# A change to a kernel

A Trainium2 kernel in Tile. Each change is traced through the code before it is run; then its result is given, and at the end why.

## The inputs

From the reference program:

~~~python
D_MODEL = 1024
BATCH = 1
SEQ = 256
DEPTH = 1
MIX_WIDTH = D_MODEL
ATT_HEADS = 8
ATT_HEAD_DIM = 64
ATT_W = ATT_HEADS * ATT_HEAD_DIM
ROPE_DIM = ATT_HEAD_DIM // 4
ROPE_THETA = 500000.0
MOBA_BLOCK = 256
MOBA_TOPK = 3
Q_BLOCK = 64
MLSTM_HEADS = 4
MLSTM_QK_DIM = 64
MLSTM_V_DIM = 128
ML_QK_W = MLSTM_HEADS * MLSTM_QK_DIM
ML_V_W = MLSTM_HEADS * MLSTM_V_DIM
MLSTM_CHUNK = 64
D_FF = 4 * D_MODEL
EPS = 1e-6
IN_SPLITS = (ATT_W, ATT_W, ATT_W, ML_QK_W, ML_QK_W, ML_V_W, ML_V_W, MLSTM_HEADS, MLSTM_HEADS)
IN_WIDTH = 3 * ATT_W + 2 * ML_QK_W + 2 * ML_V_W + 2 * MLSTM_HEADS
DEPTH_2 = 2
ATTN_HEADS = 4
HEAD_DIM = 64
ATTN_W = ATTN_HEADS * 2 * HEAD_DIM
ROT_DIM = HEAD_DIM // 4
Q_BLOCK_2 = 128
CONV_W = 512
CONV_K = 31
D_FF_2 = ((int(math.ceil(8 * D_MODEL / 3)) + 255) // 256) * 256
N_BRANCH = 2
Q_OFF = 0
K_OFF = Q_OFF + ATTN_W
V_OFF = K_OFF + ATTN_W
C_OFF = V_OFF + ATTN_W
G_OFF = C_OFF + 2 * CONV_W
N_IN = G_OFF + N_BRANCH * D_MODEL
N_MOD = 6
def setup_inputs(seed=0):
    out = dict(first_inputs(seed))
    for name, value in second_inputs(seed + 1).items():
        if name != "x":
            out[name + "_2"] = value
    return out
def setup_inputs(seed=0):
    import zlib
    import numpy as np
    out = dict(_drawn_inputs(seed))
    spreads = {}
    factors = {'b_igate': 28.357,
     'g_mlstm_out': 3.505,
     'g_mix_post': 3.405,
     'g_mlp_pre': 4.018,
     'g_mlp_post': 4.231,
     'ada_b_2': 3.423,
     'norm1_g_2': 8.0,
     'lambda_q1_2': 6.925,
     'lambda_k1_2': 5.012,
     'subln_g_2': 38.71,
     'dw_conv_b_2': 25.402,
     'conv_ln_g_2': 45.947,
     'conv_ln_b_2': 43.769,
     'norm2_g_2': 8.0,
     'final_g_2': 32.152,
     'lambda_q2_2': 2.698}
    for name, (base, spread) in spreads.items():
        noise = np.random.default_rng([zlib.crc32(name.encode()), seed]).standard_normal(out[name].shape)
        drawn = base * np.exp(spread * noise) if base else spread * noise
        out[name] = __import__('jax').numpy.asarray(drawn.astype(out[name].dtype))
    for name, factor in factors.items():
        out[name] = (out[name] * factor).astype(out[name].dtype)
    return out
~~~

## The kernel

This version passes the check below. Parts that the changes do not touch are left out, as marked.

~~~python
import math
from collections import deque
from contextlib import ExitStack
import numpy as np
import concourse.bass as bass
import concourse.tile as tile
from concourse import mybir
from concourse._compat import with_exitstack
FT = mybir.dt.float32
FR = mybir.dt.float32r
I32 = mybir.dt.int32
AF = mybir.ActivationFunctionType
OP = mybir.AluOpType
PSUM = bass.MemoryType.PSUM
D = 1024
S = 256
KC = D // 128
NL = 2
FF1 = 4096
# ... lines 20 to 26 stand in the diff
POOL = 0.75
QKV_TAPS, QKV_POOL = 6, 1.0
GATE_TAPS, GATE_POOL = 4, 1.0
LN_POOL = 0.75
ADA = ((6, 10, 2), (22, 43, 19), (64, 69, 1), (80, 104, 22), (138, 151, 4))
LAG = 3
PRE1, PRE2 = 3, 2
UPC, GAC = (3, 1), (3, 2)
# ... lines 35 to 41 stand in the diff
RED, ROWD = 5, 8
ATT = (0, 1, 2, 4, 5, 6, 7)
COLS1 = dict(aq=(0, 512), ak=(512, 512), av=(1024, 512), mq=(1536, 256), mk=(1792, 256), mv=(2048, 512),
             mo=(2560, 512))
ORDER1 = ("av", "mq", "mk", "mv", "mo")
LAM0 = [0.8 - 0.6 * math.exp(-0.3 * l) for l in range(NL)]
@with_exitstack
def tile_hybrid_then_diff(ctx: ExitStack, tc: tile.TileContext, I, out: bass.AP):
    nc = tc.nc
    V, A, G, T = nc.vector, nc.scalar, nc.gpsimd, nc.tensor
    cst = ctx.enter_context(tc.tile_pool(name="cst", bufs=1))
    wp = ctx.enter_context(tc.tile_pool(name="wp", bufs=1))
    sb = ctx.enter_context(tc.tile_pool(name="sb", bufs=1))
    pp = ctx.enter_context(tc.tile_pool(name="pp", bufs=1, space=PSUM))
    ctx.enter_context(tc.manual_schedule())
    def acc_tile():
        return pp.tile([128, 512], FT, name="bank", bufs=8)
    ps_tile = acc_tile
    def sc_tile():
        return sb.tile([128, 512], FT, name="sc", bufs=3)
    def st_tile():
        return sb.tile([128, 8], FT, name="st", bufs=12)
    def xn_tile(shape=(128, 1024)):
        return sb.tile(list(shape), FT, name="xn", bufs=2)
    def row_tile(src, off=0, n=1024, name="row"):
        t = sb.tile([128, 1024], FT, name=name)
        nc.sync.dma_start(t[:, :n], bass.AP(tensor=src.tensor, offset=src.offset + off, ap=[[0, 128], [1, n]]))
        return t
    plan = []
    def w_rows(w, r0, tag):
        plan.append((tag, w[r0:r0 + 256, :].rearrange("(k p) n -> p k n", p=128), "r"))
    def w_cols(w, c0, n, tag, part=None, kind="k"):
        v = w[:, c0:c0 + n].rearrange("(k p) n -> p k n", p=128)
        plan.append((tag, v if part is None else v[:, 4 * part:4 * part + 4, :], kind))
# ... lines 76 to 82 left out
    def ada_units(layer):
        aw = I["ada_w_2"][layer]
# ... lines 85 to 101 left out
    w1 = I["w_in"][0]
    def plan_block1():
# ... lines 104 to 110 left out
        for r in range(4):
            w_rows(I["w_out"][0], r * 256, "out1")
        up = I["w_up"][0]
# ... lines 114 to 116 left out
        plan_ffn(FF1 // 256, PRE1, ((up, 0, "up"),), (I["w_down"][0], "down"))
    def plan_layer(l):
        w = I["w_in_2"][l]
# ... lines 120 to 124 left out
        for j in range(2):
            w_cols(I["w_attn_o_2"][l], j * 512, 512, "ao", kind="c")
        for j in range(2):
            w_cols(I["w_conv_o_2"][l], j * 512, 512, "co", kind="c")
        for r in range(4):
            w_rows(I["w_out_2"][l], r * 256, "out2")
        wf = I["w_ffn_in_2"][l]
        w_pair((wf, 0, "fg"), (wf, FF2, "fu"))
        plan_ffn(FF2 // 256, PRE2, ((wf, 0, "fg"), (wf, FF2, "fu")), (I["w_ffn_out_2"][l], "fo"))
# ... lines 134 to 138 left out
    for u, i in zip((u for l in range(NL) for u in ada_units(l)), slots, strict=True):
        at.setdefault(i, []).append(u)
    main = list(plan)
    plan.clear()
    for i, u in enumerate(main):
        plan.append(u)
# ... lines 145 to 150 stand in the diff
    def issue_dma():
        if state["dma"] >= 2 * len(plan):
            return
        j, h = divmod(state["dma"], 2)
        tag, v, kind = plan[j]
        a, b = v.shape[1:]
        v = v[:, :, h * (b // 2):(h + 1) * (b // 2)] if kind == "c" else v[:, h * (a // 2):(h + 1) * (a // 2), :]
        r = wp.tile([128, 1024], FT, name="raw", bufs=RB)[:, 0:v.shape[1] * v.shape[2]]
        r = r.rearrange("p (a b) -> p a b", a=v.shape[1])
        nc.sync.dma_start(r, v)
        raws[j, h] = r
        state["dma"] += 1
    def split(r, shape):
        n = shape[0] * shape[1]
        hi = wp.tile([128, 1024], FR, name="whi", bufs=HB)
        lo = wp.tile([128, 1024], FR, name="wlo", bufs=HB)
        hi = hi[:, :n].rearrange("p (a b) -> p a b", a=shape[0])
        lo = lo[:, :n].rearrange("p (a b) -> p a b", a=shape[0])
        A.activation(hi, r, AF.Copy)
        rot["n"] += rot["pool"]
        if rot["n"] >= 1.0:
            rot["n"] -= 1.0
            G.tensor_sub(lo, r, hi.bitcast(FT))
# ... lines 174 to 176 left out
    def do_step():
        j, h = divmod(state["step"], 2)
        tag, v, kind = plan[j]
        r = raws.pop((j, h))
        if kind == "a":
            ada_step(tag, r, h)
        else:
            halves[state["made"]] = split(r, (r.shape[1], r.shape[2]))
            labels.append(tag)
# ... lines 186 to 191 stand in the diff
            if plan[state["step"] // 2][2] != "a" and (
                    state["made"] >= min(state["done"] + HB - rot["slack"], rot["cap"])):
                break
            do_step()
    def take(tag):
# ... lines 197 to 199 left out
        return halves.pop(i)
    pend = deque()
    chain = deque()
    fills = deque()
    fills2 = deque()
    bg = deque()
    delayed = []
    rate = dict(bg=4)
    def later(n, fn):
        delayed.append([n, fn])
    def step_gen(q):
        while q:
# ... lines 212 to 214 left out
            except StopIteration:
                q.popleft()
# ... lines 217 to 219 left out
    def tick():
# ... lines 221 to 226 left out
        step_gen(fills2)
        if not rot["busy"]:
            step_gen(folds)
        pump()
        for _ in range(rate["bg"]):
# ... lines 232 to 238 left out
    def mm3(o, lh, ll, rh, rl, start, stop):
        T.matmul(o, lh, rh, start=start, stop=False)
        T.matmul(o, lh, rl, start=False, stop=False)
        T.matmul(o, ll, rh, start=False, stop=stop)
    def mm_tok(o, xT, k, t, w, kk, cs, start, stop):
        ts = slice(t * 128, t * 128 + 128)
        mm3(o, xT[:, 0, k, ts], xT[:, 1, k, ts], w[0][:, kk, cs], w[1][:, kk, cs], start, stop)
    def mm_half(o, xT, k0, kn, t, w, cs, start, stop):
        ts = slice(t * 128, t * 128 + 128)
        for kk in range(kn):
            for a in range(2):
                T.matmul(o, xT[:, a, k0 + kk, ts], w[0][:, kk, cs], start=start and kk == a == 0, stop=False)
# ... lines 251 to 264 left out
    def pair(*tags):
# ... lines 266 to 300 left out
        ps = ps_tile().rearrange("p (c t) -> p c t", c=2)
# ... lines 302 to 322 left out
    def b4_half(tag, xT, after):
        ps = ps_tile().rearrange("p (c t) -> p c t", c=2)
        w = take(tag)
        for c in range(2):
            for k in range(4):
                mm_col(ps[:, c, :], xT, k, w, k, slice(c * 128, c * 128 + 128), k == 0, k == 3)
        after(ps)
        done()
    def r_half(tag, xT, k, acc, start, stop):
        w = take(tag)
        for t in range(2):
            for n in range(2):
                mm_tok(acc[t][n], xT, k, t, w, 0, slice(n * 512, n * 512 + 512), start, stop)
        done()
    def r_tail(tag, srcs, acc, fin, cap, need=None, last=False):
        rot["slack"] = 0
        pump()
        ws = [take(tag) for _ in srcs]
        rot["cap"] = state["taken"] + cap
        def mm(t, n, i):
            mm_tok(acc[t][n], srcs[i][0], srcs[i][1], t, ws[i], 0, slice(n * 512, n * 512 + 512),
                   False, i == len(ws) - 1)
        g = fin(0)
        for n in range(2):
            for i in range(len(ws)):
                if need and n == 0:
                    step_gen(fills2)
# ... lines 350 to 352 left out
        chain.append(g)
        rot["busy"] = True
# ... lines 355 to 360 left out
        for i in range(len(ws)):
# ... lines 362 to 365 left out
            if i == len(ws) - 1:
# ... lines 367 to 369 left out
                pend.append(g)
            done()
    def small(dst, src):
        nc.sync.dma_start(dst, src)
    x = [sb.tile([128, D], FT, name=f"x{t}") for t in range(2)]
    su = sb.tile([128, 4096], FT, name="T16", bufs=2)
# ... lines 376 to 389 stand in the diff
    V.memset(ones, 1.0)
    p = ps_tile()
    for _ in range(WARM):
        T.matmul(p[:, 0:128], ones, ones, start=True, stop=True)
    ident = cst.tile([128, 128], FT, name="ident")
    G.memset(ident, 0.0)
    G.affine_select(out=ident, in_=ident, compare_op=OP.not_equal, fill=1.0, base=0,
# ... lines 397 to 427 stand in the diff
        G.tensor_tensor(o, ss, nhalf[:, :n], op=OP.pow)
    def rstd2(o, st, eps):
        G.tensor_scalar(st[:, 0:1], st[:, 0:1], st[:, 1:2], eps, op0=OP.add, op1=OP.add)
        G.tensor_tensor(o, st[:, 0:1], nhalf[:, 0:1], op=OP.pow)
    def halves_of(v):
        return [v[:, n * 512:(n + 1) * 512] for n in range(2)]
    def square(t, n, xn, st):
        A.activation(halves_of(xn)[n], halves_of(x[t])[n], AF.Square, scale=1.0 / 32, accum_out=st[:, n:n + 1])
    def scale_x(t, xn, st):
        rstd2(st[:, 2:3], st, 1e-6)
        v, o = halves_of(x[t]), halves_of(xn)
        V.tensor_scalar(o[0], v[0], st[:, 2:3], None, op0=OP.mult)
        A.activation(o[1], v[1], AF.Copy, scale=st[:, 2:3])
    def pre_scale(t, ahead=0):
        st = st_tile()
# ... lines 443 to 448 left out
    def pre_trans(t, xn, hT, gc, bc):
        ts = slice(t * 128, (t + 1) * 128)
        for r in range(2):
            qs = (2 * r, 2 * r + 1)
            ps = {}
            for q in qs:
                ps[q] = ps_tile().rearrange("p (j t) -> p j t", j=4)
                for j in range(2):
                    T.transpose(ps[q][:, j, :], xn[:, (2 * q + j) * 128:(2 * q + j + 1) * 128], ident)
            for q in qs:
                for j in range(2):
                    b = bc(2 * q + j) if bc else 0.0
                    v = ps[q][:, j, :]
                    if q % 2 == 0:
                        V.tensor_scalar(v, v, gc(2 * q + j), b, op0=OP.mult, op1=OP.add)
                    else:
                        A.activation(v, v, AF.Identity, scale=gc(2 * q + j), bias=b)
            for q in qs:
                split_T(hT[:, 0, 2 * q:2 * q + 2, ts], hT[:, 1, 2 * q:2 * q + 2, ts], ps[q][:, 0:2, :])
            yield
    def run(gen):
        for _ in gen:
            pass
    def post_norm(t, acc, grow, xn, sx):
        st = st_tile()
# ... lines 474 to 481 left out
        for n in range(2):
            V.scalar_tensor_tensor(xs[n], tmp[n], st[:, 3:4], xs[n], op0=OP.mult, op1=OP.add)
# ... lines 484 to 492 left out
    def fin(post, t, acc, grow, gc, bc):
        st = st_tile()
        made = []
        def xn_of():
            if not made:
                made.append(xn_tile())
            return made[0]
        yield from post(t, acc, grow, xn_of, st)
        scale_x(t, made[0], st)
        yield
        yield from pre_trans(t, made[0], hT, gc, bc)
    def new_T():
        return sb.tile([128, 2, 8, 256], FR, name="T16", bufs=2)
    def split_T(dst_hi, dst_lo, full):
        A.activation(dst_hi, full, AF.Copy)
        V.tensor_sub(dst_lo, full, dst_hi.bitcast(FT))
    def scaled_T(dst_hi, dst_lo, full, g):
        A.activation(dst_hi, full, AF.Copy, scale=g)
        V.scalar_tensor_tensor(dst_lo, full, g, dst_hi.bitcast(FT), op0=OP.mult, op1=OP.subtract)
    hT = new_T()
# ... lines 513 to 539 stand in the diff
        expo = np.arange(0, 16, 2, dtype=np.float32) / np.float32(16)
        f1 = np.float32(THETA) ** (-expo)
        f2 = np.float32(1.0) / (np.float32(THETA) ** expo)
        tmp = sb.tile([128, 384], FT, name="P", bufs=5)
        freq = tmp[:, 0:16].rearrange("p (s i) -> p s i", s=2)
        posf = tmp[:, 16:20].rearrange("p (s t) -> p s t", s=2)
        ang, nrot = (tmp[:, o:o + 32].rearrange("p (s t i) -> p s t i", s=2, t=2) for o in (32, 64))
        for s, f in enumerate((f1, f2)):
            for i in range(8):
                G.memset(freq[:, s, i:i + 1], float(f[i]))
        V.tensor_copy(posf, posi)
        for s in range(2):
            for t in range(2):
                V.tensor_scalar(ang[:, s, t, :], freq[:, s, :], posf[:, s, t:t + 1], None, op0=OP.mult)
# ... lines 554 to 557 left out
        V.tensor_scalar(nrot, ang, 1.0 / (2 * math.pi), MAGIC, op0=OP.mult, op1=OP.add)
        V.tensor_scalar(nrot, nrot, MAGIC, None, op0=OP.subtract)
        for c in (C1, C2, C3):
            V.scalar_tensor_tensor(ang, nrot, -c, ang, op0=OP.mult, op1=OP.add)
        V.tensor_scalar(ang, ang, 3.1415925, -3.1415925, op0=OP.min, op1=OP.max)
        V.scalar_tensor_tensor(nrot, ang, -1.0, ang, op0=OP.mult, op1=OP.max)
        V.tensor_scalar(nrot, nrot, -1.0, math.pi / 2, op0=OP.mult, op1=OP.add)
        for s in range(2):
            A.activation(rc[:, s, :, 0:8], nrot[:, s], AF.Sin)
            A.activation(rs[:, s, :, 8:16], ang[:, s], AF.Sin)
            V.tensor_copy(rc[:, s, :, 8:16], rc[:, s, :, 0:8])
            V.tensor_scalar(rs[:, s, :, 0:8], rs[:, s, :, 8:16], -1.0, None, op0=OP.mult)
        yield
    col = cst.tile([128, 128], FT, name="col")
# ... lines 572 to 578 stand in the diff
    mask = cst.tile([128, 256], FT, name="mask")
    modc = cst.tile([128, NL, 6, 8], FT, name="modc")
    def gcol(nm, j):
        return col[:, ROW[nm] + j:ROW[nm] + j + 1]
    same = cst.tile([128, 128], FT, name="same")
    quad = cst.tile([128, 32], FT, name="quad")
    def setup():
        for _ in range(SETUP):
            yield
        G.memset(mask, 0.0)
        G.affine_select(out=mask[:, 128:256], in_=mask[:, 128:256], compare_op=OP.is_ge, fill=NEG, base=0,
                        pattern=[[-1, 128]], channel_multiplier=1)
        G.memset(same, 0.0)
        for d in range(-3, 4):
            G.affine_select(out=same, in_=same, compare_op=OP.not_equal, fill=1.0, base=32 * d,
                            pattern=[[-1, 128]], channel_multiplier=1)
        G.memset(quad, 1.0)
        for b, m in ((0, 1), (31, -1)):
# ... lines 597 to 605 stand in the diff
        for l in range(NL):
            for j in range(4):
                o = (l * 4 + j) * 32
                T.transpose(p[:, o:o + 31], crow[0:31, l, j * 128:(j + 1) * 128], ident[0:31, 0:31])
        V.tensor_copy(cw[:, :, 0:31], p[:, 0:256].rearrange("p (a b) -> p a b", a=8)[:, :, 0:31])
        A.activation(cact, col[:, ROW["c"]:ROW["c"] + 8], AF.Sigmoid)
        V.tensor_mul(cact, cact, col[:, ROW["c"]:ROW["c"] + 8])
        A.activation(wifh, wif, AF.Copy)
        V.tensor_sub(wifl, wif, wifh.bitcast(FT))
        set_up.append(1)
        dg = sc_tile()
        for t in range(2):
            A.activation(dg[:, t * 128:(t + 1) * 128], ident, AF.Copy, scale=r0[:, t:t + 1])
        yield
        p = ps_tile()
# ... lines 621 to 626 stand in the diff
            for i in range(2):
                pr = lamr[:, l, 2 * i, :]
                V.tensor_mul(pr, pr, lamr[:, l, 2 * i + 1, :])
                V.tensor_reduce(lst[:, 2 * l + i:2 * l + i + 1], pr, axis=mybir.AxisListType.X, op=OP.add)
        yield
# ... lines 632 to 637 left out
    adab = cst.tile([128, NL, 6, 8], FT, name="adab")
    scr = nc.dram_tensor("gate_rows", (NL * 2, 1024), FT, kind="Internal").ap()
    ada = {}
    folds = deque()
    made = set()
    written = set()
    def ada_step(tag, r, h):
        _, layer, vec, n, u = tag
        for kk in range(2):
            k = 4 * u + 2 * h + kk
            if k == 0:
                drain_q(folds)
                ada["sum"] = acc_tile()
                V.tensor_scalar(ada["sum"], r[:, 0, :], cact[:, 0:1], None, op0=OP.mult)
            else:
                V.scalar_tensor_tensor(ada["sum"], r[:, kk, :], cact[:, k:k + 1], ada["sum"],
                                       op0=OP.mult, op1=OP.add)
        if k == 7:
            folds.append(fold(layer, vec, n, ada.pop("sum")))
    def fold(layer, vec, n, a):
        yield
        if n == 0:
            ada["fold"] = sb.tile([128, 32], FT, name="fold", bufs=2)
# ... lines 661 to 667 left out
    def ada_reduce(layer, vec, R):
        if rot["busy"]:
            return later(1, lambda: ada_reduce(layer, vec, R))
        p = ps_tile()
# ... lines 672 to 675 left out
        V.scalar_tensor_tensor(c, c, 0.0 if vec in (0, 3) else 1.0, adab[:, layer, vec, :], op0=OP.add, op1=OP.add)
        if vec in (1, 4):
            c0 = ROW["n1" if vec == 1 else "n2"] + layer * 8
            V.tensor_mul(c, c, col[:, c0:c0 + 8])
# ... lines 680 to 682 left out
    def gate_row(layer, vec):
        if rot["busy"]:
            return later(1, lambda: gate_row(layer, vec))
        p = ps_tile()
        T.transpose(p[0:8, 0:128], modc[:, layer, vec, :], ident)
        g8 = sb.tile([128, 2, 128], FT, name="y", bufs=2)[0:8, 0, :]
# ... lines 689 to 691 left out
        G.dma_start(scr[i:i + 1, :].rearrange("o (j p) -> (o j) p", p=128), g8)
# ... lines 693 to 698 left out
    def ab_tile(shape, dt=FT):
        return sb.tile(list(shape), dt, name="AB", bufs=4)
    def rope(r, t, s):
        X = r[:, t].rearrange("p (h d) -> p h d", d=64)
        tmp = sb.tile([128, 384], FT, name="P", bufs=5)
        ta = tmp[:, 0:128].rearrange("p (h d) -> p h d", h=8)
        tb = tmp[:, 128:256].rearrange("p (h d) -> p h d", h=8)
        G.tensor_mul(ta, X[:, :, 0:16], rc[:, s, t, None, :].to_broadcast([128, 8, 16]))
        G.tensor_mul(tb[:, :, 0:8], X[:, :, 8:16], rs[:, s, t, None, 0:8].to_broadcast([128, 8, 8]))
        G.tensor_mul(tb[:, :, 8:16], X[:, :, 0:8], rs[:, s, t, None, 8:16].to_broadcast([128, 8, 8]))
        G.tensor_add(X[:, :, 0:16], ta, tb)
    def qk_trans(qk, qkT, t):
        for a in range(2):
            p = ps_tile().rearrange("p (j t) -> p j t", j=4)
            for j in range(4):
# ... lines 714 to 725 stand in the diff
        V.tensor_tensor_reduce(P[:, 0:128], ps[:, 0:128], mask[:, 128:256], op0=OP.add, op1=OP.min,
                               scale=-0.125, scalar=3e38, accum_out=st[:, 0:1])
        V.tensor_tensor_reduce(P[:, 128:384], ps[:, 128:384], mask, op0=OP.add, op1=OP.min,
                               scale=-0.125, scalar=3e38, accum_out=st[:, 1:2])
        A.activation(P[:, 0:128], P[:, 0:128], AF.Exp, bias=st[:, 0:1], scale=-1.0, accum_out=sums[:, 0:1])
        A.activation(P[:, 128:384], P[:, 128:384], AF.Exp, bias=st[:, 1:2], scale=-1.0,
                     accum_out=sums[:, 1:2])
        return P, st, sums
    def p_trans(P):
        ps = ps_tile()
        for j in range(3):
            T.transpose(ps[:, j * 128:(j + 1) * 128], P[:, j * 128:(j + 1) * 128], ident)
        PT = sb.tile([128, 384], FT, name="P", bufs=5)
        A.activation(PT, ps[:, 0:384], AF.Copy)
        return PT
    def hid_tile():
        return ab_tile((128, 2, 2, 256), FR)
    def ffn(ng, pre, prefix, up, down_tag, fin, mid=None, last=False):
# ... lines 744 to 747 left out
        acc = [[acc_tile() for _ in range(2)] for _ in range(2)]
        for g in range(LAG, ng):
# ... lines 750 to 755 left out
            h = hid.pop(g - LAG)
# ... lines 757 to 760 left out
    def hid_from_tok(h, full, t):
        ps = ps_tile().rearrange("p (c t) -> p c t", c=4)
        for c in range(2):
            T.transpose(ps[:, c, :], full[:, c * 128:(c + 1) * 128], ident)
        ts = slice(t * 128, t * 128 + 128)
        split_T(h[:, 0, :, ts], h[:, 1, :, ts], ps[:, 0:2, :])
    qk = [ab_tile((128, 2, 512)) for _ in range(2)]
    qkT = []
    vt = sb.tile([128, 2, 512], FT, name="vt")
    gm4 = cst.tile([4, 256], FT, name="gm4")
    uc = cst.tile([128, 2, 2, 4], FT, name="uc")
    live = {}
    def mlstm_gates():
        while not set_up:
            yield
        for _ in range(GATES):
# ... lines 777 to 785 stand in the diff
                        channel_multiplier=-1)
# ... lines 787 to 800 stand in the diff
        A.activation(e, na, AF.Exp)
        yield
        V.tensor_scalar(na, e, 2.0, None, op0=OP.add)
        V.reciprocal(na, na)
        V.tensor_mul(s, na, e)
        A.activation(s2, s, AF.Square)
        V.tensor_scalar(pl, s2, 1.0 / 17, None, op0=OP.mult)
        for n in (15, 13, 11, 9, 7, 5, 3):
            V.scalar_tensor_tensor(pl, pl, 1.0 / n, s2, op0=OP.add, op1=OP.mult)
        V.scalar_tensor_tensor(pl, pl, 1.0, s, op0=OP.add, op1=OP.mult)
        V.scalar_tensor_tensor(lf, pl, -2.0, zn, op0=OP.mult, op1=OP.add)
        yield
        yield
        pb = ps_tile()
# ... lines 815 to 818 left out
        V.tensor_sub(u, ig, pb[:, 0:8])
        A.activation(b, pb[:, 0:8], AF.Copy)
        yield
        pm = ps_tile()
        for t in range(2):
            T.transpose(pm[0:4, t * 128:(t + 1) * 128], uc[:, 0, t, :], ident)
        us = gw[0:4, 384:640]
        A.activation(us, pm[0:4, 0:256], AF.Copy)
        V.tensor_tensor_scan(gm4, pm[0:4, 0:256], us, 0.0, op0=OP.max, op1=OP.max)
        yield
        pm = ps_tile()
        for t in range(2):
            T.transpose(pm[:, t * 4:t * 4 + 4], gm4[:, t * 128:(t + 1) * 128], ident[0:4, 0:4])
        V.tensor_add(pm[:, 0:8], pm[:, 0:8], b)
# ... lines 833 to 846 stand in the diff
    for q, (tag, b, k0, kn) in enumerate(pair("aq", "ak")):
        w = take(tag)
# ... lines 849 to 862 stand in the diff
            rot["slack"] = SLACK
            rot["pool"] = POOL
        done()
    mixT = new_T()
    mixed = set()
    def need(k):
        while k not in mixed:
            assert fills or fills2
            step_gen(fills)
            step_gen(fills2)
# ... lines 873 to 899 stand in the diff
                V.tensor_scalar(P[:, 128:384], E[:, 128:384], st[:, 5:6], None, op0=OP.mult)
                live[h, "P"] = P
            yield
    mqk = sb.tile([128, 2, 2, 256], FT, name="cu")
    vone = ones[:, 0:1]
    ready = set()
    def mlstm():
# ... lines 907 to 911 left out
        G.memset(ct[:, 0:768], 0.0)
        G.affine_select(out=maskT, in_=maskT, compare_op=OP.is_ge, fill=NEG, base=0,
                        pattern=[[1, 256]], channel_multiplier=-1)
        G.affine_select(out=negh, in_=negh, compare_op=OP.not_equal, fill=-1.0, base=0,
                        pattern=[[-1, 4], [0, 128]], channel_multiplier=1)
        yield
        def decay(h):
            pm = ps_tile()
            T.matmul(pm[:, 0:256], negh[:, h, :], m, start=True, stop=True)
            E = sb.tile([128, 384], FT, name="E", bufs=3)
            V.tensor_add(E[:, 0:256], pm[:, 0:256], maskT)
            V.tensor_add(E[:, 256:384], pm[:, 128:256], maskT[:, 0:128])
            A.activation(E[:, 0:256], E[:, 0:256], AF.Exp, bias=uc[:, 0, 0, h:h + 1])
# ... lines 925 to 938 stand in the diff
            po = ps.rearrange("p (t d) -> p t d", t=2)
            for t in range(2):
                for o, n in ((po[:, t, 0:128], 128), (po[:, t, 128:129], 1)):
                    rh = [v1[:, s, h, :] if n == 128 else vone for s in range(2)]
                    T.matmul(o, E[:, t * 128:(t + 1) * 128], rh[0], start=True, stop=(t == 0))
                    if t == 1:
                        T.matmul(o, E[:, 256:384], rh[1], start=False, stop=True)
            st = st_tile()
            V.tensor_copy(st[:, 0:2], po[:, :, 128])
            V.scalar_tensor_tensor(st[:, 0:2], st[:, 0:2], -1.0, st[:, 0:2], op0=OP.mult, op1=OP.max)
            V.tensor_max(st[:, 0:2], st[:, 0:2], uc[:, 1, :, h])
            V.reciprocal(st[:, 2:4], st[:, 0:2])
            for t in range(2):
                A.activation(Y[:, h, t, :], po[:, t, 0:128], AF.Square, scale=st[:, 2 + t:3 + t],
# ... lines 953 to 955 left out
            live[h, "y"] = po, st
        def scale(h):
            po, st = live.pop((h, "y"))
            for t in range(2):
                A.activation(Y[:, h, t, :], po[:, t, 0:128], AF.Copy, scale=st[:, 6 + t:7 + t])
        def gate(h):
            V.tensor_mul(Y[:, h], Y[:, h], gm[:, :, h * 128:(h + 1) * 128])
        def put(h):
            ps = ps_tile()
            for t in range(2):
                T.transpose(ps[:, t * 128:(t + 1) * 128], Y[:, h, t, :], ident)
            scaled_T(mixT[:, 0, 4 + h, :], mixT[:, 1, 4 + h, :], ps[:, 0:256], gcol("go", h))
# ... lines 968 to 982 left out
    fills.append(attention1())
    for tag in ORDER1:
        if tag in ("mq", "mk"):
            b_block(tag, hT, lambda ps, a=("mq", "mk").index(tag): V.tensor_mul(
                mqk[:, a], ps, rrow[:, None, :].to_broadcast([128, 2, 256])))
            if tag == "mk":
                later(1, lambda: fills2.append(mlstm()))
# ... lines 990 to 994 left out
        for acc in a_block(tag, hT):
# ... lines 996 to 1008 left out
    hT = new_T()
# ... lines 1010 to 1044 left out
    def end_mlp(t, acc, gc, bc):
        nonlocal hT
        if t == 0:
            hT = new_T()
        yield from fin(post_norm, t, acc, gmlp, gc, bc)
    ffn(FF1 // 256, PRE1, prefix1, up1, "down", to_layer(0, end_mlp))
    for l in range(NL):
# ... lines 1052 to 1055 left out
        def evac(t, acc):
            sg = sc_tile()
# ... lines 1058 to 1068 left out
        def conv():
            sums = [v.rearrange("p (j t) -> p j t", j=2)[:, j, :] for v in (acc_tile(), acc_tile()) for j in range(2)]
            for j in range(4):
                V.tensor_scalar(sums[j], cu[:, j, 0:256], cw[:, l * 4 + j, 0:1], gcol("cb", l * 4 + j),
                                op0=OP.mult, op1=OP.add)
# ... lines 1074 to 1081 left out
            rot["pool"] = LN_POOL
            s3 = xn_tile((128, 4, 256))
            for _ in range(LN[0]):
                yield
            p = ps_tile()
            for j in range(4):
                T.matmul(p[:, 0:256], ones, ca[:, j, :], start=(j == 0), stop=(j == 3))
            V.scalar_tensor_tensor(ca, p[:, None, 0:256].to_broadcast([128, 4, 256]), -1.0 / 512, ca,
                                   op0=OP.mult, op1=OP.add)
# ... lines 1091 to 1093 left out
            for _ in range(LN[1]):
                yield
            p = ps_tile()
# ... lines 1097 to 1102 left out
            G.tensor_tensor(st[:, 2:4], st[:, 0:2], nhalf[:, 0:2], op=OP.pow)
            dg = s3[:, 3, :]
            for t in range(2):
                A.activation(dg[:, t * 128:(t + 1) * 128], ident, AF.Copy, scale=st[:, 2 + t:3 + t])
            for _ in range(LN[2]):
# ... lines 1108 to 1110 left out
            p = ps_tile()
# ... lines 1112 to 1115 left out
            uT.extend(ab_tile((128, 4, 256), FR) for _ in range(2))
            for j in range(4):
                if j % 2 == 0:
                    act = ps_tile().rearrange("p (j t) -> p j t", j=2)
                A.activation(act[:, j % 2, :], ca[:, j, :], AF.Silu, scale=gcol("lg", l * 4 + j),
                             bias=gcol("lb", l * 4 + j))
                if j % 2:
                    split_T(*(u[:, j - 1:j + 1, :] for u in uT), act)
                    yield
        a2_block(pair("ga", "gb"), hT, settle, evac, HOLDZ)
        rate["bg"] = QKV_TAPS
        rot["pool"] = QKV_POOL
        qk = [ab_tile((128, 2, 512)) for _ in range(2)]
        qkT = [ab_tile((128, 4, 256)) for _ in range(2)]
        vt = sb.tile([128, 2, 512], FT, name="vt")
        for a, tag in enumerate(("q", "k")):
            for acc in a_block(tag, hT):
                for t in range(2):
                    A.activation(qk[a][:, t, :], acc[t], AF.Copy)
                    rope(qk[a], t, 1)
        oT = []
        vready = []
        def attention2():
            for t in range(2):
                yield from qk_trans(qk, qkT, t)
# ... lines 1141 to 1147 stand in the diff
            def combine(h):
                E0, s0, sums = live.pop((h, 0))
                P1, s1, _ = live.pop((h, 1))
                V.scalar_tensor_tensor(s1[:, 6:8], s1[:, 4:6], nlam[:, l:l + 1], sums, op0=OP.mult, op1=OP.mult)
                A.activation(s0[:, 4:6], sums, AF.Square, scale=1e-5 ** 0.5)
                for q, cs in ((0, slice(0, 128)), (1, slice(128, 384))):
                    V.scalar_tensor_tensor(P1[:, cs], P1[:, cs], s1[:, 6 + q:7 + q], E0[:, cs],
                                           op0=OP.mult, op1=OP.add)
                live[h, "P"] = P1, s0
            def turn(h):
                P, st = live.pop((h, "P"))
                live[h, "T"] = p_trans(P), st
            def read(h):
                assert vready
                PT, st = live.pop((h, "T"))
                ps = acc_tile()
                vh = [vt[:, s, h * 128:(h + 1) * 128] for s in range(2)]
                T.matmul(ps[:, 0:128], PT[:, 0:128], vh[0], start=True, stop=True)
                T.matmul(ps[:, 128:256], PT[:, 128:256], vh[0], start=True, stop=False)
                T.matmul(ps[:, 128:256], PT[:, 256:384], vh[1], start=False, stop=True)
                y = sb.tile([128, 2, 128], FT, name="y", bufs=2)
# ... lines 1169 to 1171 left out
                G.tensor_add(st[:, 0:2], st[:, 0:2], st[:, 4:6])
                G.tensor_tensor(st[:, 2:4], st[:, 0:2], nhalf[:, 0:2], op=OP.pow)
                live[h, "y"] = y, ps, st
            def scale(h):
                y, ps, st = live[h, "y"]
                for t in range(2):
                    A.activation(y[:, t, :], ps[:, t * 128:(t + 1) * 128], AF.Copy, scale=st[:, 2 + t:3 + t])
            def put(h):
                y = live.pop((h, "y"))[0]
                ps = ps_tile()
                for t in range(2):
                    T.transpose(ps[:, t * 128:(t + 1) * 128], y[:, t, :], ident)
                scaled_T(oT[0][:, h, :], oT[1][:, h, :], ps[:, 0:256], sgl[:, l:l + 1])
            steps = (lambda h: score(h, 1), lambda h: score(h, 0), combine, turn, read, scale, put)
            for i in range(ATT[-1] + 7):
                for e, fn in sorted(zip(ATT, steps), key=lambda s: -s[0]):
# ... lines 1188 to 1191 left out
            attended.append(1)
        fills.append(attention2())
        for acc in a_block("v", hT):
            for t in range(2):
                A.activation(vt[:, t, :], acc[t], AF.Copy)
            vready.append(1)
        gt = sb.tile([128, 16, 256], FT, name="T16", bufs=2)
        rate["bg"] = min(rate["bg"], GATE_TAPS)
        rot["pool"] = GATE_POOL
        for j in range(8):
            b_block("gate", hT, lambda ps, j=j: A.activation(gt[:, 2 * j:2 * j + 2, :], ps, AF.Copy))
# ... lines 1203 to 1213 left out
        mixT = new_T()
# ... lines 1215 to 1224 left out
        hT = new_T()
# ... lines 1226 to 1242 left out
        def up2(g):
            h = hid_tile()
            sg = []
# ... lines 1246 to 1255 left out
        def end_layer(t, acc, gc, bc):
            nonlocal hT
            if t == 0:
                hT = new_T()
# ... lines 1260 to 1292 left out
~~~

## The check

Each version is built for the chip and then run in the instruction-level simulator with its race detector on. The run must end, and the outputs must be finite and agree with the reference within bounds. A version can fail by a data race, a semaphore race, a deadlock, NaN or inf, wrong values, a read of memory that it has not written, or a refusal by the build. The simulator fills memory that was never written with NaN and refuses most reads of bytes that still belong to an earlier tile. Tile gives a tile its slot at its first write; tiles of one tag take their slots in the order in which the code first writes them, while other ready work may be reordered; a deadlock over slots is found when the kernel is built.

## Change 1, to the kernel above

~~~diff
--- before.py
+++ after.py
@@ -20,7 +20,7 @@
 FF2 = 2816
 THETA = 500000.0
 NEG = -1e30
-HB, RB, XB = 9, 8, 1
+HB, RB, XB = 9, 8, 4
 SLACK = 2
 HOLDZ, HOLDF = 8, 7
 CAP = 6
@@ -35,7 +35,8 @@
 TAIL = 5
 WARM = 7
 EARLY, CHAIN, TWO = 1, 3, 0
-SETUP, GATES = 3, 1
+SETUP, GATES = 2, 1
+LOADS = 3
 LN = (1, 2, 2)
 SIG = (1, 2)
 FDEL, ZDEL = 2, 3
@@ -145,6 +146,7 @@
         plan.extend(at.get(i, ()))
     raws = {}
     halves = {}
+    loads = deque()
     rot = dict(n=0.0, pool=POOL, cap=1 << 30, slack=SLACK, busy=False)
     state = dict(dma=0, step=0, made=0, taken=0, done=0)
     labels = []
@@ -186,6 +188,9 @@
             state["made"] += 1
         state["step"] += 1
         issue_dma()
+        for _ in range(LOADS):
+            if loads:
+                nc.sync.dma_start(*loads.popleft())
     def pump(most=99):
         while state["step"] < 2 * len(plan) and most > 0:
             most -= 1
@@ -376,14 +381,25 @@
     rows = su[:, 0:128]
     rowa = su[:, 128:256]
     lamr = su[:, 256:768].rearrange("p (l i d) -> p l i d", l=2, i=4)
-    wif = su[:, 768:1056].rearrange("p (k n) -> p k n", k=8)
+    wif = su[:, 768:832].rearrange("p (k n) -> p k n", k=8)
     crow = su[:, 1056:2080].rearrange("p (l n) -> p l n", l=2)
     row0 = su[0:8, 2080:2208]
     small(x[0], I["x"][0, 0:128, :])
     small(row0, I["g_mix_pre"].rearrange("l (j p) -> (l j) p", p=128))
-    for _ in range(XB):
+    issue_dma()
+    small(x[1], I["x"][0, 128:256, :])
+    for _ in range(1, XB):
         issue_dma()
-    small(x[1], I["x"][0, 128:256, :])
+    ROW = {}
+    n0 = 0
+    for nm, src in (("g_mlp_pre", I["g_mlp_pre"]), ("c", I["c_2"]), ("n1", I["norm1_g_2"]),
+                    ("n2", I["norm2_g_2"]), ("lg", I["conv_ln_g_2"]), ("lb", I["conv_ln_b_2"]),
+                    ("cb", I["dw_conv_b_2"]), ("sg", I["subln_g_2"]), ("go", I["g_mlstm_out"])):
+        v = src.rearrange("l (j p) -> (l j) p", p=128)
+        small(rows[n0:n0 + v.shape[0], :], v)
+        ROW[nm] = n0
+        n0 += v.shape[0]
+    small(rowa[0:96, :], I["ada_b_2"].rearrange("l (j p) -> (l j) p", p=128))
     for _ in range(XB, RB):
         issue_dma()
     ones = cst.tile([128, 128], FT, name="ones")
@@ -397,31 +413,18 @@
                     pattern=[[-1, 128]], channel_multiplier=1)
     nhalf = cst.tile([128, 8], FT, name="nhalf")
     G.memset(nhalf, -0.5)
-    G.memset(su[:, 0:256], 0.0)
-    G.memset(wif, 0.0)
     posi = cst.tile([128, 2, 2], I32, name="posi")
-    small(posi[:, 0, :], I["positions"].rearrange("o (t p) -> p (o t)", p=128))
-    small(posi[:, 1, :], I["positions_2"].rearrange("o (t p) -> p (o t)", p=128))
-    ROW = {}
-    n0 = 0
-    for nm, src in (("g_mlp_pre", I["g_mlp_pre"]), ("c", I["c_2"]), ("n1", I["norm1_g_2"]),
-                    ("n2", I["norm2_g_2"]), ("lg", I["conv_ln_g_2"]), ("lb", I["conv_ln_b_2"]),
-                    ("cb", I["dw_conv_b_2"]), ("sg", I["subln_g_2"]), ("go", I["g_mlstm_out"])):
-        v = src.rearrange("l (j p) -> (l j) p", p=128)
-        small(rows[n0:n0 + v.shape[0], :], v)
-        ROW[nm] = n0
-        n0 += v.shape[0]
-    small(rowa[0:96, :], I["ada_b_2"].rearrange("l (j p) -> (l j) p", p=128))
-    small(crow[0:31], I["dw_conv_w_2"].rearrange("l k o c -> k l (o c)"))
+    bif = cst.tile([128, 8], FT, name="bif")
     wv = w1.rearrange("(k p) n -> p k n", p=128)
-    small(wif[:, :, 0:4], wv[:, :, 3072:3076])
-    small(wif[:, :, 32:36], wv[:, :, 3076:3080])
-    bif = cst.tile([128, 8], FT, name="bif")
+    loads.append((wif, wv[:, :, 3072:3080]))
     for i, nm in enumerate(("b_igate", "b_fgate")):
-        small(bif[:, 4 * i:4 * i + 4], bass.AP(tensor=I[nm].tensor, offset=I[nm].offset, ap=[[0, 128], [1, 4]]))
+        loads.append((bif[:, 4 * i:4 * i + 4], bass.AP(tensor=I[nm].tensor, offset=I[nm].offset, ap=[[0, 128], [1, 4]])))
+    loads.append((crow[0:31], I["dw_conv_w_2"].rearrange("l k o c -> k l (o c)")))
+    loads.append((posi[:, 0, :], I["positions"].rearrange("o (t p) -> p (o t)", p=128)))
+    loads.append((posi[:, 1, :], I["positions_2"].rearrange("o (t p) -> p (o t)", p=128)))
     for i, nm in enumerate(("lambda_q1_2", "lambda_k1_2", "lambda_q2_2", "lambda_k2_2")):
         src = I[nm]
-        small(lamr[:, :, i, :], bass.AP(tensor=src.tensor, offset=src.offset, ap=[[0, 128], [64, 2], [1, 64]]))
+        loads.append((lamr[:, :, i, :], bass.AP(tensor=src.tensor, offset=src.offset, ap=[[0, 128], [64, 2], [1, 64]])))
     def rstd(o, ss, inv_n, eps):
         n = ss.shape[-1]
         G.tensor_scalar(ss, ss, inv_n, eps, op0=OP.mult, op1=OP.add)
@@ -513,27 +516,30 @@
     col0 = cst.tile([128, 8], FT, name="col0")
     r0 = cst.tile([128, 2], FT, name="r0")
     xt = {}
-    def turn_x(t):
-        for q in range(2):
-            xt[t, q] = ps_tile()
-            for j in range(4):
-                T.transpose(xt[t, q][:, j * 128:(j + 1) * 128], x[t][:, (4 * q + j) * 128:(4 * q + j + 1) * 128], ident)
-    def scale_T(t, q):
-        for j in range(4):
-            k, ts = 4 * q + j, slice(t * 128, (t + 1) * 128)
-            scaled_T(hT[:, 0, k, ts], hT[:, 1, k, ts], xt[t, q][:, j * 128:(j + 1) * 128], col0[:, k:k + 1])
+    def turn_x(t, then=lambda: None):
+        xt[t] = ps_tile(), ps_tile()
+        for k in range(8):
+            T.transpose(xt[t][k % 2][:, k // 2 * 128:k // 2 * 128 + 128], x[t][:, k * 128:(k + 1) * 128], ident)
+            if k == 2:
+                then()
+    def scale_T(t, k0, kn):
+        ts = slice(t * 128, (t + 1) * 128)
+        for k in range(k0, k0 + kn):
+            scaled_T(hT[:, 0, k, ts], hT[:, 1, k, ts], xt[t][k % 2][:, k // 2 * 128:k // 2 * 128 + 128], col0[:, k:k + 1])
     def root(t):
         st, junk = st_tile(), xn_tile()
         for n in range(2):
             square(t, n, junk, st)
         rstd2(r0[:, t:t + 1], st, 1e-6)
-    turn_x(0)
-    p = ps_tile()
-    T.transpose(p[:, 0:8], row0, ident[0:8, 0:8])
-    V.tensor_copy(col0, p[:, 0:8])
+    def first_gain():
+        p = ps_tile()
+        T.transpose(p[:, 0:8], row0, ident[0:8, 0:8])
+        V.tensor_copy(col0, p[:, 0:8])
+    turn_x(0, first_gain)
     rot["pool"] = 0.0
-    scale_T(0, 0)
+    scale_T(0, 0, 2)
     pump(1)
+    scale_T(0, 2, 2)
     rc = cst.tile([128, 2, 2, 16], FT, name="rc")
     rs = cst.tile([128, 2, 2, 16], FT, name="rs")
     def rotary():
@@ -572,7 +578,7 @@
     cw = cst.tile([128, 8, 32], FT, name="cw")
     cact = cst.tile([128, 8], FT, name="cact")
     sgl = cst.tile([128, 2], FT, name="sgl")
-    wifh, wifl = (sb.tile([128, 384], FR, name="E", bufs=3)[:, 0:288].rearrange("p (k n) -> p k n", k=8)
+    wifh, wifl = (sb.tile([128, 384], FR, name="E", bufs=3)[:, 0:64].rearrange("p (k n) -> p k n", k=8)
                   for _ in range(2))
     rrow = sb.tile([128, 384], FT, name="E", bufs=3)[:, 0:256]
     nlam = cst.tile([128, 2], FT, name="nlam")
@@ -597,9 +603,9 @@
             G.affine_select(out=quad, in_=quad, compare_op=OP.is_ge, fill=0.0, base=b,
                             pattern=[[0, 8], [-32 * m, 4]], channel_multiplier=m)
         p = ps_tile()
-        T.transpose(p[:, 0:128], rows, ident)
-        T.transpose(p[:, 128:256], rowa, ident)
-        V.tensor_copy(col, p[:, 0:128])
+        T.transpose(p[:, 0:n0], rows[0:n0], ident[0:n0, 0:n0])
+        T.transpose(p[:, 128:224], rowa[0:96], ident[0:96, 0:96])
+        V.tensor_copy(col[:, 0:n0], p[:, 0:n0])
         V.tensor_copy(adab.rearrange("p l s j -> p (l s j)"), p[:, 128:224])
         yield
         p = ps_tile()
@@ -621,6 +627,7 @@
         T.matmul(p[:, 0:256], ones, dg[:, 0:256], start=True, stop=True)
         A.activation(rrow, p[:, 0:256], AF.Copy)
         yield from rotary()
+    def lambdas():
         lst = st_tile()
         for l in range(NL):
             V.tensor_scalar(sgl[:, l:l + 1], gcol("sg", l), 1.0 - LAM0[l], None, op0=OP.mult)
@@ -714,12 +721,14 @@
                 T.transpose(p[:, j, :], qk[a][:, t, j * 128:(j + 1) * 128], ident)
             A.activation(qkT[a][:, :, t * 128:(t + 1) * 128], p, AF.Copy)
             yield
-    def score_exp(qkT, blk, po, stay):
-        ps = ps_tile()
-        q = qkT[0][po:po + 64, blk, :]
-        k = qkT[1][po:po + 64, blk, :]
-        T.matmul(ps[:, 0:128], q[:, 0:128], k[:, 0:128], start=True, stop=True)
-        T.matmul(ps[:, 128:384], q[:, 128:256], k, start=True, stop=True)
+    def scores(qkT, blk):
+        pair = [ps_tile(), ps_tile()]
+        for qs, ks, o in ((0, 128, 0), (128, 256, 128)):
+            for ps, po in zip(pair, (0, 64)):
+                T.matmul(ps[:, o:o + ks], qkT[0][po:po + 64, blk, qs:qs + 128], qkT[1][po:po + 64, blk, 0:ks],
+                         start=True, stop=True)
+        return pair
+    def soft_exp(ps, stay):
         P = ps if stay else sb.tile([128, 384], FT, name="P", bufs=5)
         st = st_tile()
         sums = ps[:, 384:386] if stay else st[:, 2:4]
@@ -777,9 +786,9 @@
             yield
         ps = ps_tile()
         for k in range(8):
-            mm3(ps[0:36, 0:256], wifh[:, k, :], wifl[:, k, :], hT[:, 0, k, :], hT[:, 1, k, :], k == 0, k == 7)
+            mm3(ps[0:8, 0:256], wifh[:, k, :], wifl[:, k, :], hT[:, 0, k, :], hT[:, 1, k, :], k == 0, k == 7)
         gw = xn_tile()
-        A.activation(gw[0:36, 0:256], ps[0:36, 0:256], AF.Copy)
+        A.activation(gw[0:8, 0:256], ps[0:8, 0:256], AF.Copy)
         tri = gw[:, 256:384]
         G.memset(tri, 1.0)
         G.affine_select(out=tri, in_=tri, compare_op=OP.is_ge, fill=0.0, base=0, pattern=[[1, 128]],
@@ -787,14 +796,14 @@
         yield
         pt, pg = ps_tile(), ps_tile()
         for t in range(2):
-            T.transpose(pt[:, t * 36:t * 36 + 36], gw[0:36, t * 128:(t + 1) * 128], ident[0:36, 0:36])
+            T.transpose(pt[:, t * 8:t * 8 + 8], gw[0:8, t * 128:(t + 1) * 128], ident[0:8, 0:8])
         ig, zn, e, s, s2, lf, b = (gw[:, 640 + 8 * i:648 + 8 * i] for i in range(7))
         z, na, pl = (pg[:, 8 * i:8 * i + 8] for i in range(3))
         for t in range(2):
             ts = slice(4 * t, 4 * t + 4)
-            V.scalar_tensor_tensor(ig[:, ts], pt[:, t * 36:t * 36 + 4], r0[:, t:t + 1], bif[:, 0:4],
+            V.scalar_tensor_tensor(ig[:, ts], pt[:, t * 8:t * 8 + 4], r0[:, t:t + 1], bif[:, 0:4],
                                    op0=OP.mult, op1=OP.add)
-            V.scalar_tensor_tensor(z[:, ts], pt[:, t * 36 + 32:t * 36 + 36], r0[:, t:t + 1], bif[:, 4:8],
+            V.scalar_tensor_tensor(z[:, ts], pt[:, t * 8 + 4:t * 8 + 8], r0[:, t:t + 1], bif[:, 4:8],
                                    op0=OP.mult, op1=OP.add)
         V.tensor_scalar(zn, z, 0.0, None, op0=OP.min)
         V.scalar_tensor_tensor(na, zn, 2.0, z, op0=OP.mult, op1=OP.subtract)
@@ -833,14 +842,14 @@
         A.activation(uc[:, 1].rearrange("p t h -> p (t h)"), pm[:, 0:8], AF.Exp, scale=-1.0)
         yield
     fills.append(setup())
-    fills2.append(mlstm_gates())
+    fills2.extend((mlstm_gates(), lambdas()))
     def evac(t, acc):
         for a in range(2):
             A.activation(qk[a][:, t, :], acc[a], AF.Copy, scale=r0[:, t:t + 1])
         def gen():
             for a in range(2):
                 rope(qk[a], t, 0)
-                yield
+            yield
         fills.append(gen())
     outs = [[acc_tile(), acc_tile()] for _ in range(2)]
     rot["slack"] = 0
@@ -849,14 +858,15 @@
         for t in range(2):
             if (q, t) == (0, 1):
                 turn_x(1)
-                scale_T(1, 0)
+                scale_T(1, 0, 2)
                 pump(1)
+                scale_T(1, 2, 2)
             mm_half(outs[t][b], hT, k0, kn, t, w, slice(0, 512), k0 == 0, k0 + kn == 8)
-        if q == 1:
-            scale_T(0, 1)
-            scale_T(1, 1)
-        if q in (2, 3):
-            root(q - 2)
+        if q in (1, 2):
+            scale_T(q - 1, 4, 4)
+        if q in (3, 4):
+            root(q - 3)
+        rot["cap"] = q + 3 if q < 4 else 1 << 30
         if q == 7:
             for t in range(2):
                 evac(t, outs[t])
@@ -873,27 +883,30 @@
     def attention1():
         qkT.extend(ab_tile((128, 4, 256)) for _ in range(2))
         for t in range(2):
-            yield from qk_trans(qk, qkT, t)
+            run(qk_trans(qk, qkT, t))
+            yield
         for i in range(11):
             while i > 2 and "av" not in ready:
                 yield
             if 0 <= i - 3 < 8:
                 h = i - 3
-                PT = live.pop((h, "T"))
-                if h % 2 == 0:
-                    live["o"] = ps_tile()
-                po = (h % 2) * 64
-                o = live["o"][po:po + 64, 0:256]
-                T.matmul(o, vt[:, 0, h * 64:(h + 1) * 64], PT[:, 0:256], start=True, stop=False)
-                T.matmul(o[:, 128:256], vt[:, 1, h * 64:(h + 1) * 64], PT[:, 256:384], start=False, stop=True)
                 if h % 2 == 1:
-                    split_T(mixT[:, 0, h // 2, :], mixT[:, 1, h // 2, :], live["o"][:, 0:256])
+                    ps = ps_tile()
+                    PT = [live.pop((h - 1, "T")), live.pop((h, "T"))]
+                    for s, cs, ps_cs in ((0, slice(0, 256), slice(0, 256)), (1, slice(256, 384), slice(128, 256))):
+                        for a in range(2):
+                            hs = slice((h - 1 + a) * 64, (h + a) * 64)
+                            T.matmul(ps[64 * a:64 * a + 64, ps_cs], vt[:, s, hs], PT[a][:, cs],
+                                     start=s == 0, stop=s == 1)
+                    split_T(mixT[:, 0, h // 2, :], mixT[:, 1, h // 2, :], ps[:, 0:256])
                     mixed.add(h // 2)
             if 0 <= i - 2 < 8:
                 live[i - 2, "T"] = p_trans(live.pop((i - 2, "P")))
             if i < 8:
                 h = i
-                E, st, sums = score_exp(qkT, h // 2, (h % 2) * 64, True)
+                if h % 2 == 0:
+                    live["s"] = scores(qkT, h // 2)
+                E, st, sums = soft_exp(live["s"][h % 2], True)
                 P = sb.tile([128, 384], FT, name="P", bufs=5)
                 V.reciprocal(st[:, 4:6], sums)
                 V.tensor_scalar(P[:, 0:128], E[:, 0:128], st[:, 4:5], None, op0=OP.mult)
@@ -925,14 +938,15 @@
             A.activation(E[:, 256:384], E[:, 256:384], AF.Exp, bias=uc[:, 0, 1, h:h + 1])
             live[h, "E"] = E
         def weigh(h):
-            po = (h % 2) * 64
-            qT = mqk[po:po + 64, 0, h // 2, :]
-            kT = mqk[po:po + 64, 1, h // 2, :]
-            ps = ps_tile()
-            T.matmul(ps[:, 0:256], kT[:, 0:128], qT, start=True, stop=True)
-            T.matmul(ps[:, 256:384], kT[:, 128:256], qT[:, 128:256], start=True, stop=True)
+            if h % 2 == 0:
+                live["w"] = [ps_tile(), ps_tile()]
+                for cs, qs, ks in ((slice(0, 256), slice(0, 256), slice(0, 128)),
+                                   (slice(256, 384), slice(128, 256), slice(128, 256))):
+                    for ps, po in zip(live["w"], (0, 64)):
+                        T.matmul(ps[:, cs], mqk[po:po + 64, 1, h // 2, ks], mqk[po:po + 64, 0, h // 2, qs],
+                                 start=True, stop=True)
             E = live[h, "E"]
-            V.scalar_tensor_tensor(E, ps[:, 0:384], 0.125, E, op0=OP.mult, op1=OP.mult)
+            V.scalar_tensor_tensor(E, live["w"][h % 2][:, 0:384], 0.125, E, op0=OP.mult, op1=OP.mult)
         def read(h):
             E = live.pop((h, "E"))
             ps = ps_tile()
@@ -1141,7 +1155,9 @@
             oT.extend(ab_tile((128, 4, 256), FR) for _ in range(2))
             live = {}
             def score(h, c):
-                live[h, c] = score_exp(qkT, h, 64 * c, c == 0)
+                if c == 1:
+                    live["s"] = scores(qkT, h)
+                live[h, c] = soft_exp(live["s"][c], c == 0)
                 if c == 1:
                     _, st, sums = live[h, c]
                     V.reciprocal(st[:, 4:6], sums)
~~~

### Trace

1. The diff, hunk by hunk.
- `XB` goes 1 to 4, `SETUP` 3 to 2, and `LOADS = 3` is new.
- `loads` is a deque; `do_step` sends up to three of its entries after `issue_dma()`.
- `wif` shrinks to 64 columns of `su`. Row DMAs move ahead of the last four of the first eight weight DMAs, and two memsets of `su` go. `bif`, `crow`, `posi`, `lamr` and `wif` become deferred DMAs.
- `turn_x` spreads eight transposes over two banks, even k in one and odd k in the other; `scale_T` takes a range of k; `first_gain` runs after k = 2.
- `wifh`/`wifl` become 64 columns; the transposes of `rows`/`rowa` are cut to `n0` and 96 partitions.
- `lambdas` leaves `setup` and goes to `fills2` behind the gates.
- `scores`/`soft_exp` replace `score_exp`; `weigh` and the reads of `attention1` work on pairs of heads.
- Gates use 8 rows in place of 36.
- In the q loop the later `scale_T` calls move to q = 1, 2, `root` moves from q = 2, 3 to q = 3, 4, and `rot["cap"] = q + 3` is set.

2. Rows without the memsets. `n0` sums 8 + 8 + 16 + 16 + 8 + 8 + 8 + 2 + 4 = 78. `rows[0:n0]` is covered by the row DMAs, and `rowa[0:96]` by 2 x 6 x 8 = 96 rows. The transposes read only those, and `col[:, 0:n0]` covers every `ROW` offset. No unwritten row is read here.

3. Narrow gate weights. Source columns 3072:3080 fill `wif` as [128, 8, 8], 64 columns. The matmul gives 8 rows, and after the transpose the input gates sit at `t * 8` to +4 and the forget gates at `t * 8 + 4` to +8. `pt` uses 16 columns. The shapes agree.

4. Are the deferred loads traced before their readers? There are 1 + 2 + 1 + 2 + 4 = 10 entries, so four steps are needed. The `pump(1)` before the loop sends `wif` and `bif` twice; the one inside q = 0 sends `crow` and both `posi`. The cap then permits three made halves after q = 0 and four after q = 1, so the `lamr` loads follow once pumping goes on. The first reader of `wif` and `crow` is the fourth resume of `setup`. With pumping in the ticks, these loads come early enough.

5. The first banks. `turn_x(0)` writes k = 0, 1, 2, then `first_gain` takes its own bank and `col0` is copied, then k = 3 to 7 go on. `xt[t][k % 2]` at column `k // 2 * 128` is read with the same formula. With four accumulators and two pairs of `xt`, eight banks are live at q = 0; the t = 0 pair is last read at q = 1 and the t = 1 pair at q = 2. The rows transpose of `setup` comes on its third resume. `scale_T(0, 4, 4)` needs no new bank, so no cycle shows.

6. `hT` for the projections. Before the q loop, k 0 to 3 of t = 0 are scaled; at (0, 1) the same k of t = 1. The rest follow at q = 1 and q = 2. `pair` is left out; with two weights and two k per half, k 4 would first come at q = 4. That is early enough under this order.

7. Now `r0`. Its writers are
`if q in (3, 4):` / `root(q - 3)`,
where `root(t)` ends in `rstd2(r0[:, t:t + 1], st, 1e-6)`. So column 0 is traced at q = 3 and column 1 at q = 4. No other printed line writes `r0`. Its first reader is in `setup`:
`A.activation(dg[:, t * 128:(t + 1) * 128], ident, AF.Copy, scale=r0[:, t:t + 1])` for t = 0, 1.
On which resume does that run?

8. Count the resumes of `setup`. With `SETUP = 2`, resumes 1 and 2 end at the loop's yields. Resume 3 builds the masks and transposes `rows`, then yields. Resume 4 transposes `crow`, makes `cact`, `wifh` and `wifl`, appends to `set_up`, and goes straight into the `dg` loop with no yield between. The read is on resume 4.

9. Count the ticks. `setup` is appended to `fills` before the loop, as its first entry. The body of `done` and the head of `tick` are left out. In the q loop the only printed call that can tick is the final `done()`; `rot["cap"]` is set just before it, where it would govern a pump inside it. One step per half gives resume 1 at q = 0, 2 at q = 1, 3 at q = 2 and 4 at q = 3. `root(0)` has just been traced at q = 3. `root(1)` is traced at q = 4, after that `done()`. More ticks per half would make the read earlier still.

10. Check the count against the previous constants. With `SETUP = 3` the read was on resume 5, at q = 4, while `root` ran at q = 2 and 3: one half to spare. The change moves the read one half earlier and the write one half later, so the order turns over. Tile derives dependencies from the order of tracing, so the late write is held behind the read, and the read is not held for the write. `r0` is a `cst` tile of its own that no memset touches, so column 1 holds the simulator's fill.

11. What follows from it. `scale=r0[:, 1:2]` is a per-partition operand never written; `dg[:, 128:256]` becomes NaN, and the `ones` matmul carries it into `rrow` and then `mqk`. The first event is the unwritten read.

12. The gates. `set_up` is appended at q = 3, and with `GATES = 1` the matmuls come about q = 4, after `hT` is complete at q = 2. Their reads of `r0` come a resume later, about q = 5, after `root(1)`. Only the `dg` read is early.

13. `lambdas` and the slot of `su`. `mixT` needs the slot of `su`, first written in `attention1` at i = 4. The gates take about eight resumes, so `lambdas` would run near q = 11 to 13. `attention1` is appended after q = 7, behind two rope generators, and reaches i = 4 near tick 16. The margin is small but positive.

14. Paired matmuls. `scores` and `weigh` put row tiles 0 and 64 into separate banks. The PSUM page of the Trainium skill forbids different row tiles in one bank, and separate banks avoid it. In `attention1` the two heads write partitions 0:64 and 64:128 of one bank from the same rows; the zero region covers only the quadrants written, so neither start clears the other's bits. `live["s"]` is made at even h and read at h and h + 1; in layer two it is made at c = 1, which `steps` runs for a head before c = 0.

15. Weighing. The places in steps 2 to 6 and 12 to 14 hold on the printed lines. The fault is the read of `r0[:, 1:2]` on resume 4 of `setup`, one half before `root(1)`. It rests on the tick count, whose body is not printed; a tick that skipped `fills` once would remove it. The forecast is a read of memory never written, with NaN as its consequence.

Verdict before the run: it reads memory that it has not written, or goes out of bounds (chance of passing: 35 in 100).

### Result

The version read memory that it had not written, or went out of bounds.

~~~text
RuntimeError: Attempt to read data for sbuf tensor r0_122 (id: 24) accessed memory that's uninitialized
~~~

## Trying a fix

Steps 7 to 11 found this fault: the tensor `r0_122` of the message is the tile `r0`, read by the `dg` loop of `setup` before `root(1)`. The message names no column. A guard on both `root` calls makes the order independent of the tick count.

~~~diff
--- before.py
+++ after.py
@@ -517,4 +517,5 @@
     r0 = cst.tile([128, 2], FT, name="r0")
     xt = {}
+    rooted = []
     def turn_x(t, then=lambda: None):
         xt[t] = ps_tile(), ps_tile()
@@ -532,4 +533,5 @@
             square(t, n, junk, st)
         rstd2(r0[:, t:t + 1], st, 1e-6)
+        rooted.append(t)
     def first_gain():
         p = ps_tile()
@@ -620,4 +622,6 @@
         V.tensor_sub(wifl, wif, wifh.bitcast(FT))
         set_up.append(1)
+        while len(rooted) < 2:
+            yield
         dg = sc_tile()
         for t in range(2):
~~~

The `dg` loop can now be traced only after both columns of `r0` are written, likely one resume later, at q = 4. `set_up` keeps its place, so the gates still read `r0` near q = 5. The rope generators and `attention1` queue behind `setup` and move with it, which leaves `lambdas` more room before `mixT` takes the slot of `su`. The remaining risk is a hidden second fault in banks, slots or deferred loads. Chance of passing: 77 in 100.

The patched version passed the check.

The run confirms that the message goes once `root(1)` precedes the `dg` read; the patched version was not run on a chip. The guard cures the fault and likely costs one resume of `setup`. That the rope generators and `attention1` move with it, and so leave `lambdas` more room, is not borne out. With one tick per half and the printed yields, the guarded `setup` ends near q = 6, while the rope generators are appended only at q = 7. They would be delayed only if left-out lines hold enough further yields. "independent of the tick count" holds for that read alone: the gates' reads of `r0` come after `set_up.append(1)`, outside the guard, and still rest on it. One plain `yield` there would likely do as well.

## Why change 1 failed

The rule that never-written memory may as a rule not be read comes from the check's statement. Before the change, `SETUP` 3 put this read on resume 5, at q = 4, and `root` at q = 2 and 3 came first.

A chip would be harmed (not run): the write of `r0` column 1 is traced after the read, so the read does not wait for it, and stale bytes become a scale that reaches `rrow` and `mqk`.

The trace in hindsight. Steps 7 to 10 decided it. One false step: step 5, "eight banks are live at q = 0". Each q writes `outs[t][b]` for one b, and a slot is taken at first write, so q = 0 has two accumulators and four `xt` banks, six; eight is reached no earlier than q = 1. Its conclusion stands.

Step 9's one tick per half rested on left-out lines. The failure fits it, but the patched version waits on `rooted` whatever the count, so its pass does not test it for the `dg` read. Steps 6 and 13 rested on the unprinted `pair` and tick estimates; the pass shows no fault there in the simulator, with the end of `setup` likely one resume later than in the version that failed. The run showed no second fault.

To carry over. When a change alters a generator's yield count or moves a write within the loop that steps it, count on which resume each unguarded read falls and check that its writer is traced earlier.
